# A change to a kernel

A Trainium2 kernel in Tile. Each change is traced through the code before it is run; then its result is given, and at the end why.

## The inputs

From the reference program:

~~~python
D_MODEL = 1024
BATCH = 1
SEQ = 1024
DEPTH = 2
CTX_LEN = 256
GRID_W = 64
D_MIX = D_MODEL
W_BR = D_MIX // 4
EPS = 1e-6
RW_HEAD = 64
RW_HEADS = W_BR // RW_HEAD
RW_DECAY_RANK = 64
RW_A_RANK = 64
RW_SHIFT = 3 * W_BR + 2 * RW_DECAY_RANK + 2 * RW_A_RANK
RW_COLS = RW_SHIFT + W_BR
RW_GN_EPS = 64e-5
S5_CH = 16
S5_GROUPS = W_BR // S5_CH
S5_P = 64
S5_COLS = 2 * W_BR
SSD_HEADDIM = 64
SSD_HEADS = W_BR // SSD_HEADDIM
SSD_NGROUPS = 2
SSD_N = 64
SSD_CONV = 5
SSD_CHUNK = 128
SSD_XBC = W_BR + 2 * SSD_NGROUPS * SSD_N
SSD_COLS = SSD_XBC + 2 * SSD_HEADS + W_BR
GLA_HEADS = 4
GLA_DK = (W_BR // 2) // GLA_HEADS
GLA_DV = W_BR // GLA_HEADS
GLA_RANK = 16
GLA_TAU = 16.0
GLA_CHUNK = 64
GLA_COLS = 2 * GLA_HEADS * GLA_DK + W_BR + 2 * GLA_RANK + W_BR
N_IN = RW_COLS + S5_COLS + SSD_COLS + GLA_COLS
kernel_name = 'hybrid_parallel_heads_rwkv7_s5_ssd_gla_dit'
_first_inputs = setup_inputs
_narrow_inputs = setup_inputs
~~~

The reference program's inputs, by name, type and shape:

~~~text
x: float32 [1, 1024, 1024]
c: float32 [1, 1024]
ctx: float32 [1, 256, 1024]
c_ctx: float32 [1024]
ada_w: float32 [2, 1024, 3072]
ada_b: float32 [2, 3072]
norm_pre: float32 [2, 1024]
norm_post: float32 [2, 1024]
w_in: float32 [2, 1024, 3368]
w_out: float32 [2, 1024, 1024]
rw_mu: float32 [2, 1024]
rw_w0: float32 [2, 2, 256]
rw_w2: float32 [2, 2, 64, 256]
rw_a0: float32 [2, 2, 256]
rw_a2: float32 [2, 2, 64, 256]
rw_kk: float32 [2, 256]
rw_ka: float32 [2, 256]
rw_rk: float32 [2, 4, 64]
rw_ln_w: float32 [2, 256]
rw_ln_b: float32 [2, 256]
s5_a_re: float32 [2, 2, 16, 64]
s5_a_im: float32 [2, 2, 16, 64]
s5_log_dt: float32 [2, 2, 16]
s5_b_re: float32 [2, 2, 16, 64, 16]
s5_b_im: float32 [2, 2, 16, 64, 16]
s5_c_re: float32 [2, 2, 16, 16, 64]
s5_c_im: float32 [2, 2, 16, 16, 64]
s5_d: float32 [2, 256]
s5_glu_w: float32 [2, 256, 256]
s5_glu_b: float32 [2, 256]
ssd_conv_w: float32 [2, 5, 512]
ssd_conv_b: float32 [2, 512]
ssd_dt_bias: float32 [2, 2, 4]
ssd_a_log: float32 [2, 2, 4]
ssd_d: float32 [2, 4]
ssd_norm: float32 [2, 256]
gla_g2: float32 [2, 2, 16, 128]
gla_gb: float32 [2, 2, 128]
gla_norm: float32 [2, 256]
~~~

## The kernel

This version passes the check below. Parts that the changes do not touch are left out, as marked.

~~~python
import functools
import itertools
import math
from contextlib import ExitStack
import numpy as np
import concourse.bass as bass
import concourse.tile as tile
from concourse import mybir
F32 = mybir.dt.float32
F32R = mybir.dt.float32r
I32 = mybir.dt.int32
AF = mybir.ActivationFunctionType
OP = mybir.AluOpType
PSUM = bass.MemoryType.PSUM
DRAM = bass.MemoryType.DRAM
L = 2
TX = 1024
TC = 256
NT = TX + TC
D = 1024
KD = D // 128
TS = NT + 8
EPS = 1e-6
GN_EPS = 64e-5
RWC = math.exp(-0.5)
XBLK = [(256, 512), (768, 512), (0, 256)]
BLK = [(0, 256), (256, 512), (768, 512)]
RW0, S50, SD0, GL0 = 0, 1280, 1792, 2568
def _r(a, n):
    return list(range(a, a + n))
CH_TILES = {
    "gq": _r(GL0, 128), "gk": _r(GL0 + 128, 128),
    "misc": _r(GL0 + 512, 32) + _r(SD0 + 512, 8),
    "sx0": _r(SD0, 128), "sx1": _r(SD0 + 128, 128), "sB": _r(SD0 + 256, 128), "sC": _r(SD0 + 384, 128),
    "u0": _r(S50, 128), "u1": _r(S50 + 128, 128),
# ... lines 36 to 42 left out
TOK_TILES = {
    "gv": _r(GL0 + 256, 256), "gg": _r(GL0 + 544, 256), "sz": _r(SD0 + 520, 256),
}
W_SLOTS = []
# ... lines 47 to 51 left out
W_IDX = {s: i for i, s in enumerate(W_SLOTS)}
PAR = {}
# ... lines 54 to 59 left out
NPAR = _o
MAT = {}
# ... lines 62 to 65 left out
NMAT = _o
# ... lines 67 to 72 left out
CON, ACON, RCON = {}, {}, {}
# ... lines 74 to 80 left out
def width(d):
    return sum(w for _, w in d.values())
def constants():
    cs = [np.zeros((128, width(d)), np.float32) for d in (CON, ACON, RCON)]
    def put(n, a):
        for c, d in zip(cs, (CON, ACON, RCON)):
            if n in d:
                o, w = d[n]
                c[:, o:o + w] = np.asarray(a, np.float32).reshape(128, w)
# ... lines 90 to 118 left out
def _cols(v):
    return np.ascontiguousarray(np.asarray(v).reshape(-1, 128).T)
def prep(i):
    g = {k: np.asarray(v) for k, v in i.items()}
    a = dict(zip(("con", "acon", "rcon"), constants()))
    i = np.arange(128)
    a["stri"] = np.concatenate([i[:, None] > i, i[:, None] < i], 1).astype(np.float32)
    a["hT"] = np.ascontiguousarray(np.concatenate([g["ctx"][0].T, g["x"][0].T], 1))
    a["cT"] = np.ascontiguousarray(np.stack([g["c"][0].reshape(KD, 128).T, g["c_ctx"].reshape(KD, 128).T], 2).reshape(128, 16))
    a["ada"] = np.ascontiguousarray(g["ada_w"].reshape(L, KD, 128, 3 * D))
    w = np.zeros((L, len(W_SLOTS), 128, 1024), np.float32)
    for n, cols in CH_TILES.items():
# ... lines 131 to 142 left out
        def put(n, v):
            o, c = PAR[n]
            par[l][:, o:o + c] = np.asarray(v).reshape(128, c)
# ... lines 146 to 165 left out
        def putm(n, v):
            o, c = MAT[n]
            mat[l][:, o:o + c] = v.reshape(128, c)
# ... lines 169 to 177 left out
        putm("gluw", g["s5_glu_w"][l].reshape(2, 128, 256).transpose(1, 0, 2))
        def puts(n, v):
            o, c = S5P[n]
            s5p[l][:v.shape[0], o:o + c] = v.reshape(v.shape[0], c)
        puts("ldt", np.repeat(g["s5_log_dt"][l], 64, axis=0))
        puts("are", g["s5_a_re"][l].transpose(0, 2, 1).reshape(128, 16))
        puts("aim", g["s5_a_im"][l].transpose(0, 2, 1).reshape(128, 16))
        puts("bre", g["s5_b_re"][l].transpose(0, 2, 1, 3).reshape(128, 256))
        puts("bim", g["s5_b_im"][l].transpose(0, 2, 1, 3).reshape(128, 256))
        puts("cre", g["s5_c_re"][l].transpose(0, 3, 1, 2).reshape(128, 256))
        puts("cim", g["s5_c_im"][l].transpose(0, 3, 1, 2).reshape(128, 256))
        puts("d", np.ascontiguousarray(g["s5_d"][l].reshape(16, 16).T))
    a["par"], a["mat"], a["s5p"] = par, mat, s5p
    return a
PA = dict(pc=2, ps=3, pz=1, pj=2)
PB = dict(pc=2, ps=3, pj=3)
PS = dict(px=2, pu=1, p5=1, pi=1, pb=2, ps=1)
PC = dict(pn=2, pj=5)
NT_, NQ_, NH_ = (8,11,6)
ORDER = (3, 2, 4, 1, 0)
SJ = (3,5,6,7,9,10,11)
MO = ('pqgsr', 'gsr')
RL = ('sm rp rl hp tp qp|re rx', 're hp tp qp rx|rp sm rl')
CL = ('oy oo ob|oa', 'oa oy oo|ob')
RA = "pvpv"
AA = "ppvv"
EG = dict(bk="aa", ad="pppp", dg="aaaa", bb="pp", b0="p", b1="v", tk="pp", am="p", ar="vp", sp="p", bt="aa")
RN = (3, 2, 10)
NF = 2
WB = (4, 6)
G1 = ("misc gk", "misc gk gq")
LE = "vvvv"
AL = "hp sm rp tp qp"
class K:
    def __init__(self, nc, tc, A, es):
        self.nc, self.tc, self.A = nc, tc, A
        self.cp = es.enter_context(tc.tile_pool(name="cp", bufs=1))
        self.con = self.cp.tile([128, width(CON)], F32, name="con")
        nc.sync.dma_start(out=self.con, in_=A["con"])
        self.dr = es.enter_context(tc.tile_pool(name="dr", bufs=1, space=DRAM))
        self.yd = [self.dr.tile([D, NT], F32, name=f"yd{l}") for l in range(L)]
        self.hd = self.dr.tile([D, NT], F32, name="hd")
        self.s5t, self.md, self.pars = {}, {}, {}
    def c(self, n):
        if n in CON:
            o, w = CON[n]
            return self.con[:, o:o + w]
        o, w = (RCON if self.rwkv else ACON)[n]
        return self.pcon[:, o:o + w]
    def load_con(self, rwkv):
        self.rwkv = rwkv
        d, n = (RCON, "rcon") if rwkv else (ACON, "acon")
        self.pcon = self.S(n, [128, width(d)])
        self.nc.sync.dma_start(out=self.pcon, in_=self.A[n])
        a, b = (MAT["w2"][0], NMAT) if rwkv else (0, MAT["w2"][0])
        self.mat, self.mat0 = self.S(n + "m", [128, b - a]), a
        self.nc.sync.dma_start(out=self.mat, in_=self.A["mat"][self.l, :, a:b])
    def pools(self, es, nts=0, nq=0, nh=0, left=(), right=(), **psum):
        self.npsum, self.nt, self.nq, self.nh = psum, nts, nq, nh
        pool = lambda n, **kw: es.enter_context(self.tc.tile_pool(name=n, bufs=1, reuse_waits="tile", **kw))
        for side, names in (("left", left), ("right", right)):
            for n in names:
                setattr(self, n, pool(n, side=side))
        self.where = {}
        self.pp = {t: pool("p_" + t, space=PSUM) for t in psum}
    def T(self, name, shape=(128, NT), dt=F32):
        return self.tp.tile(list(shape), dt, name=name, tag="T", bufs=self.nt)
    def Q(self, name, shape=(128, 512), dt=F32):
        return self.qp.tile(list(shape), dt, name=name, tag="Q", bufs=self.nq)
    def H(self, name, shape=(128, 4, 160), dt=F32):
        return self.hp.tile(list(shape), dt, name=name, tag="H", bufs=self.nh)
    def S(self, name, shape, dt=F32, bufs=1):
        return self.sm.tile(list(shape), dt, name=name, tag=name, bufs=bufs)
    def P(self, tag="ps"):
        return self.pp[tag].tile([128, 512], F32, name=tag, tag=tag, bufs=self.npsum[tag])
    def ring(self, name, shape, n):
        ts = [self.Q(name, shape) for _ in range(n)]
        for t in ts:
            self.nc.gpsimd.memset(t, 0.0)
        return itertools.cycle(ts)
    def put(self, out, in_):
        self.nc.scalar.dma_start(out=out, in_=in_)
    def mm(self, out, lhsT, rhs, start=True, stop=True):
        self.nc.tensor.matmul(out, lhsT, rhs, start=start, stop=stop, skip_group_check=True)
    def act(self, out, in_, f, bias=None, scale=None):
        kw = {}
        if bias is not None:
            kw["bias"] = bias
        if scale is not None:
            kw["scale"] = scale
        self.nc.scalar.activation(out=out, in_=in_, func=f, **kw)
    def tt(self, out, a, b, op, e="v"):
        (self.nc.vector if e == "v" else self.nc.gpsimd).tensor_tensor(out, a, b, op)
    def ts(self, out, a, s1, s2, op0, op1, e="v"):
        (self.nc.vector if e == "v" else self.nc.gpsimd).tensor_scalar(out, a, s1, s2, op0, op1)
    def stt(self, out, a, s, b, op0, op1):
        self.nc.vector.scalar_tensor_tensor(out, a, s, b, op0, op1)
    def load_par(self, l):
        self.pars[l] = self.cp.tile([128, NPAR], F32, name="par", tag="par", bufs=2)
        self.nc.sync.dma_start(out=self.pars[l], in_=self.A["par"][l])
    def p(self, n, i=0, w=1, l=None):
        o, c = PAR[n]
        return self.pars[self.l if l is None else l][:, o + i:o + i + w]
    def m(self, n):
        o, c = MAT[n]
        return self.mat[:, o - self.mat0:o - self.mat0 + c]
    def rsqrt(self, tag, in_, scale, eps):
        n, w = in_.shape[1], dict(qn=2, qs=5, qg=20).get(tag, 8)
        x, y, t = [self.cp.tile([128, w], F32, name=tag + v, tag=tag + v, bufs=2)[:, :n] for v in "xyt"]
        self.ts(x, in_, scale, eps, OP.mult, OP.add)
        self.ts(y.bitcast(I32), x.bitcast(I32), -0.5, 1597463007.0, OP.mult, OP.add)
        for _ in range(3):
            self.tt(t, y, y, OP.mult)
            self.stt(t, t, -0.5, x, OP.mult, OP.mult)
            self.stt(y, t, 1.5, y, OP.add, OP.mult)
        return y
    def head_norm(self, tag, ps, sq, scale, eps):
        n = sq.shape[1] // 128
        for j in range(n):
            self.mm(ps[:, 2 * j:2 * j + 2], sq[:, j * 128:(j + 1) * 128], self.c("bones")[:, ::64])
        y = self.rsqrt(tag, ps[:, :2 * n], scale, eps)
        for j in range(n):
            for h in range(2):
                self.mm(ps[64 * h:64 * h + 64, j * 128:(j + 1) * 128], y[:, 2 * j + h:2 * j + h + 1].to_broadcast([128, 64]), self.c("ident"))
    def y_out(self, Y, jobs, row, scale):
        for i in range(2):
            for j0 in range(jobs[0], jobs[-1] + 1, 4):
                js = [j for j in jobs if j0 <= j < j0 + 4]
                ps = self.P()
                for j in js:
                    self.nc.tensor.transpose(ps[:, (j - j0) * 128:(j - j0 + 1) * 128],
                                             Y[j // 5][:, j % 5, i * 128:(i + 1) * 128], self.c("ident"))
                n = 128 * len(js)
                yt = self.Q("yt")
                self.act(yt[:, :n], ps[:, :n], AF.Copy, scale=scale[i])
                self.put(self.yd[self.l][row + i * 128:row + (i + 1) * 128, j0 * 128:j0 * 128 + n], in_=yt[:, :n])
    def gla(self, src, outs):
        nc, c = self.nc, self.c
        t0 = 0 if outs else TC
        misc = src["misc"]
        ngb = self.S("ngb", [128, 2])
        self.ts(ngb, self.p("ggb", 0, 2), -1.0, None, OP.mult, OP.bypass)
        ES = []
        for d in range(2):
            e, s = self.T("g_e"), self.T("g_s")
            for b0, n in BLK:
                ps = self.P()
                self.mm(ps[:, :n], self.m("g2")[:, d * 128:(d + 1) * 128], misc[:, b0:b0 + n])
                self.act(e[:, b0:b0 + n], ps[:, :n], AF.Abs, bias=self.p("ggb", d))
                self.act(s[:, b0:b0 + n], ps[:, :n], AF.Relu, bias=ngb[:, d:d + 1], scale=-1.0)
# ... lines 328 to 334 left out
        gall, gs = self.S("gall", [128, 2, 20, 4]), self.S("g_gs", [128, 2, 20])
        k, q = src["gk"], src["gq"]
        for d in range(2):
            e, cs = ES[d]
# ... lines 339 to 344 left out
            mid, last = (32, 63) if d == 0 else (31, 0)
            cm = self.S("g_cm", [128, 20], bufs=2)
            em = self.S("g_em", [128, 20], bufs=2)
            nc.vector.tensor_copy(cm, c3[:, :, mid])
            self.act(em, cm, AF.Exp, scale=-1.0 / 16)
# ... lines 350 to 369 left out
        V = src["gv"]
        kring = self.ring("g_kp", [128, 2, 2, 128], 2)
        pring = self.ring("g_pa", [128, 4, 128], 2)
        Y = [self.T("g_Y", [128, 5, 256]) for _ in range(2)]
        St = Sp = None
        for s in range(20):
            ch = [s, 3 - s if s < 4 else 23 - s]
            jb = [x // 2 for x in ch]
            if s % 2 == 0:
                kp = next(kring)
                ps = self.P()
                for d in range(2):
# ... lines 382 to 386 left out
                if first and (outs or s >= 4):
                    for j in (jb if jb[0] != jb[1] else jb[:1]):
                        self.gla_pair(j, qe, ke, next(pring), V, Y)
            if s > 0 and (outs or s >= 4):
                ps = self.P("pc")[:, :256]
                for d in range(2):
                    r = 64 * (ch[d] % 2)
# ... lines 394 to 398 left out
            if s == 19:
                break
            ps = self.P("pc")[:, :128]
            for d in range(2):
                j, r = jb[d], ch[d] % 2
                for h in range(4):
                    self.mm(ps[32 * h:32 * h + 32, d * 64:(d + 1) * 64], kp[:, d, r, 32 * h:32 * h + 32], V[j // 5][:, j % 5, h * 64:(h + 1) * 64])
            cur = ps.rearrange("p (d v) -> p d v", d=2)
            Sd = self.S("g_Sd", [128, 2, 64], bufs=2)
            if Sp is not None:
                self.tt(Sd, cur, Sp, OP.add)
                cur = Sd
# ... lines 411 to 418 left out
        for h in range(2):
# ... lines 420 to 424 left out
            self.tt(s4, y4, y4, OP.mult, "p")
            ss = self.S("g_ss", [128, 20], bufs=2)
            nc.vector.tensor_reduce(ss[:, :4 * n], s4, mybir.AxisListType.X, OP.add)
            rs = self.rsqrt("qg", ss[:, :4 * n], 1.0 / 64, EPS)
# ... lines 429 to 449 left out
        ps = self.P()
# ... lines 451 to 453 left out
    def ssd(self, src, outs):
# ... lines 455 to 457 left out
        for i, nm in ((2, "sB"), (3, "sC"), (0, "sx0"), (1, "sx1")):
# ... lines 459 to 464 left out
            o = sx[nm] = self.T("s_x")
            self.act(o[:, 0:TC], a[:, 0:TC], AF.Silu)
            self.act(o[:, TC:], a[:, TC + 4:TC + 4 + TX], AF.Silu)
        x0, x1, B, C = [sx[n] for n in ("sx0", "sx1", "sB", "sC")]
# ... lines 469 to 472 left out
        ps = self.P()
        misc = src["misc"]
# ... lines 475 to 492 left out
        ps = self.P()
# ... lines 494 to 510 left out
        Y = [self.T("s_Y", [128, 5, 256]) for _ in range(2)]
# ... lines 512 to 571 left out
        self.y_out(Y, jobs, 512, [self.p("ssdn", i) for i in range(2)])
    def ssd_pair(self, j, B, C, cp, xt, stri, lap, dt, Y):
        nc, c = self.nc, self.c
        cj = C[:, j * 128:(j + 1) * 128]
        nc.scalar.copy(cp[0:64, 0, :], cj[0:64])
        nc.scalar.copy(cp[64:128, 1, :], cj[64:128])
        pc = self.P()
        self.mm(pc[:, :256], B[:, j * 128:(j + 1) * 128], cp.rearrange("p g t -> p (g t)"))
        ps = self.P()
# ... lines 581 to 597 left out
        ps = pc[:, 256:]
# ... lines 599 to 603 left out
        self.tt(y, ps, y, OP.add)
    def cmul(self, o_r, o_i, a_r, a_i, b_r, b_i, tmp, e="vv", conj=False):
        self.tt(o_r, a_r, b_r, OP.mult, e[0])
        self.tt(tmp[0], a_i, b_i, OP.mult, e[0])
        self.tt(o_r, o_r, tmp[0], OP.add if conj else OP.subtract, e[0])
        self.tt(o_i, a_i, b_r, OP.mult, e[1])
        self.tt(tmp[-1], a_r, b_i, OP.mult, e[1])
        self.tt(o_i, o_i, tmp[-1], OP.subtract if conj else OP.add, e[1])
    def s5_prep(self, l):
# ... lines 613 to 617 left out
        def par(n):
            o, w = S5P[n]
            return z0[:, NT - cut + o:][:, :w] if o < cut else z2[:, NT - NS5P + o:][:, :w]
        at = {id(z): 0 for z in (z0, z1, z2)}
        def sm(z, *shape):
            n = math.prod(shape)
            o = at[id(z)]
            at[id(z)] = o + n
            v = z[:, o:o + n]
            return v if len(shape) == 1 else v.rearrange("p (a b) -> p a b", b=shape[1])
# ... lines 628 to 669 left out
        are, aim = par("are"), par("aim")
# ... lines 671 to 687 left out
        def gb(a):
            return a.unsqueeze(2).to_broadcast([128, 16, 16])
# ... lines 690 to 712 left out
        st = [self.dr.tile([128, 8, 640], F32, name=f"s5t{l}{q}") for q in range(4)]
        kd = [self.dr.tile([16, 4, 272], F32, name=f"s5k{l}{q}") for q in range(4)]
        md = [self.dr.tile([8, 16, 4, 128], F32, name=f"s5m{l}{q}") for q in range(4)]
        self.s5t[l] = (st, md)
        for q in range(4):
            gs = slice(q * 4, q * 4 + 4)
            def put(i, t):
                f = t.rearrange("p a b -> p (a b)")
                nc.sync.dma_start(out=st[q][:, i, :f.shape[1]], in_=f)
# ... lines 722 to 724 left out
            W = [self.H(f"z_w{i}", sh4) for i in range(2)]
# ... lines 726 to 734 left out
            O = [self.H(f"z_o{i}", sh4) for i in range(2)]
# ... lines 736 to 784 left out
    def s5_jobs(self, outs):
# ... lines 786 to 790 left out
        yq = [self.dr.tile([8, 16, 8, 160], F32, name=f"yq{l}{hh}") for hh in range(2)]
        y = []
        def quarter(q):
            self.s5_quarter(self.fd[f"u{q // 2}"], q, st[q], md[q], yq[q // 2], c0, nk)
        def gelu(hh):
            yp = self.T("z_yp", [128, 8, 160])
            for g in range(8):
                nc.sync.dma_start(out=yp[g * 16:(g + 1) * 16, :, c0:], in_=yq[hh][:, :, g, c0:].rearrange("t c k -> c t k"))
            y.append(self.T("z_yy"))
            self.act(y[-1].rearrange("p (k t) -> p k t", t=8)[:, c0:], yp[:, :, c0:].rearrange("p t k -> p k t"), AF.Gelu_apprx_tanh)
# ... lines 801 to 818 left out
        P = functools.partial
        for at, f in zip(SJ, (P(quarter, 0), P(quarter, 1), P(gelu, 0), P(quarter, 2), P(quarter, 3), P(gelu, 1), gate)):
            jobs.setdefault(at, []).append(f)
        return jobs
    def s5_quarter(self, ud, q, st, md, yq, c0, nk):
        nc = self.nc
        g0 = q % 2 * 4
        def get(i, w=160):
            t = self.H("z_st", [128, 4, w])
            nc.sync.dma_start(out=t.rearrange("p a b -> p (a b)"), in_=st[:, i, :4 * w])
            return t
# ... lines 830 to 832 left out
        B = []
        for i in range(2):
            W = get(i, 128)
# ... lines 836 to 846 left out
        ec, es = get(4), get(5)
# ... lines 848 to 855 left out
        Z = [t0, B[1]]
# ... lines 857 to 864 left out
        X = []
# ... lines 866 to 873 left out
        M = self.H("z_M", [128, 4, 128])
        nc.sync.dma_start(out=M, in_=md.rearrange("s c g f -> (s c) g f"))
        O = [get(2 + i, 128) for i in range(2)]
# ... lines 877 to 887 left out
    def R(self, name, shape, bufs=1, dt=F32):
        return self.rpool(name).tile(list(shape), dt, name=name, tag=name, bufs=bufs)
    def rpool(self, name):
        return getattr(self, self.where.get(name, "rp"))
    def rzero(self, name, shape, n):
        if name not in self.rz:
            pool = self.rpool(name)
            ts = [pool.tile(list(shape), F32, name=f"{name}{i}", tag=f"{name}{i}", bufs=1) for i in range(n)]
            for t in ts:
                self.nc.gpsimd.memset(t, 0.0)
            self.rz[name] = itertools.cycle(ts)
        return next(self.rz[name])
    def copy(self, e, o, i):
        if e == "p":
            self.pcopy(o, i)
        else:
            (self.nc.scalar.copy if e == "a" else self.nc.vector.tensor_copy)(o, i)
    def pcopy(self, o, i):
        self.ts(o, i, 1.0, 0.0, OP.mult, OP.add, "p")
    def rm_put(self, i, t, a=0, b=NT):
        self.nc.sync.dma_start(out=self.rm[a // 128:b // 128, :, i, :].rearrange("k p t -> p k t"),
                               in_=t.rearrange("p (k t) -> p k t", t=128))
    def rw_proj(self, n, hi, lo, outs):
        kind = n[0] if n[0] in "rkv" else n
        j = {"r": 0, "k": 2, "v": 4, "wl": 6, "al": 7}[kind] + (int(n[1]) if kind in "rkv" else 0)
        mu, om = self.p("mu", j), self.omu[:, j:j + 1]
        W = self.weights(n)
        halo = prev = None
        for b, (b0, m) in enumerate(BLK):
            if kind == "r" and not outs and b == 0:
                continue
            f = self.proj_ps(W, hi[b], lo[b], m)
            self.late()
            o = self.R("i_o", [128, 512], 6)[:, :m]
            self.act(o, f, AF.Copy, scale=om)
            add = lambda v, g: self.stt(v, g, mu, v, OP.mult, OP.add)
            if b == 0:
                if kind in "rk":
                    add(o[:, 1:], f[:, :m - 1])
                else:
                    add(o[:, :m - 1], f[:, 1:])
            elif kind in "rk":
                v, g = [t.rearrange("p (r x) -> p r x", x=64) for t in (o, f)]
                a, c = (1, 0) if kind == "r" else (0, 1)
                add(v[:, :, a:64 - c], g[:, :, c:64 - a])
            elif kind == "v":
                add(o[:, 64:], f[:, :m - 64])
                if b == 2:
                    add(o[:, :64], halo)
                else:
                    halo = self.R("x_h", [128, 64], 2)
                    self.nc.scalar.copy(halo, f[:, m - 64:])
            else:
                add(o[:, :m - 64], f[:, 64:])
                if b == 2:
                    add(prev[:, BLK[1][1] - 64:], f[:, :64])
                    self.rw_mixed(n, kind, prev, BLK[1][0])
                else:
                    prev = o
                    continue
            self.rw_mixed(n, kind, o, b0)
# ... lines 949 to 957 left out
            def norm():
                ps = self.P("pj")[:, :m]
                self.head_norm("qk", ps, sq, 1.0, EPS)
                self.stt(sq, o, self.kkh[:, hp:hp + 1], ps, OP.mult, OP.mult)
                self.rm_put(RM[n] + 2, sq, b0, b0 + m)
            self.lates.append(norm)
    def late(self):
        for f in self.lates:
            f()
        self.lates.clear()
    def rw(self, outs, side={}):
        nc, c = self.nc, self.c
        self.rz = {}
        for p, ns in (("re", "in th a cs eP BK AD Ad N X Am tp Rm Bb"), ("rx", "AR A"), ("rl", "ks yt fin f0 yw")):
            self.where.update({"r_" + n: p for n in ns.split()})
        self.load_con(True)
        sc = self.S("r_sc", [128, 16], F32)
        okb, kah, w0h, a0h = sc[:, 0:2], sc[:, 2:4], sc[:, 4:8], sc[:, 8:12]
        self.ts(okb, self.p("ka", 0, 2), -0.5, 1.0, OP.mult, OP.add)
        self.ts(kah, self.p("ka", 0, 2), 0.5, None, OP.mult, OP.bypass)
        self.ts(w0h, self.p("w0", 0, 4), 0.5, None, OP.mult, OP.bypass)
        self.ts(a0h, self.p("a0", 0, 4), 0.5, None, OP.mult, OP.bypass)
        self.zero = self.S("r_z", [128, 512], mybir.dt.bfloat16)
        nc.gpsimd.memset(self.zero, 0.0)
        self.rsc = dict(okb=okb, kah=kah, w0=w0h, a0=a0h)
        self.ks, self.yt = {}, {}
        S = None
        Ws = [dict(w=w, bi=[w, 1 - w if w < 2 else 11 - w], need=outs or w >= 2) for w in range(10)]
        for i in range(10 + 4):
            for f in side.get(i, ()):
                f()
            for st in ORDER:
                k = i - st
                if not 0 <= k < 10:
                    continue
                W = Ws[k]
                if st == 0:
                    self.rw_elem(W)
                elif st == 1:
                    self.rw_pair(W)
                elif st == 2:
                    self.rw_inv(W)
                    self.rw_vals(W)
                elif st == 3:
                    S = self.rw_chain(W, S)
                else:
                    self.rw_out(W)
                    if W["need"] and not self.rw_first(W, 0):
                        self.rw_final(W["bi"])
    def rw_first(self, W, d):
        b = W["bi"][d]
        other = b if d == 1 else (1 - b if b < 2 else 11 - b)
        return other > W["w"]
    def rw_elem(self, W):
        nc, c = self.nc, self.c
        bi, sc, need = W["bi"], self.rsc, W["need"]
        X = []
# ... lines 1015 to 1020 left out
        for d in range(2):
            ps = self.P("ps").rearrange("p (m a t) -> p m a t", m=2, a=2)
            for i, (row, mat) in enumerate(((4, "w2"), (5, "a2"))):
                m = self.m(mat).rearrange("p (d f) -> p d f", d=2)
                for hp in range(2):
                    self.mm(ps[:, i, hp], m[:, d, hp * 128:(hp + 1) * 128], X[d][:, row])
            for i, (bias, o) in enumerate((("w0", th), ("a0", av))):
                for hp in range(2):
                    u = d * 2 + hp
                    self.act(o[:, d, hp], ps[:, i, hp], AF.Tanh, bias=sc[bias][:, u:u + 1], scale=0.5)
        cs = cst.rearrange("p a b t -> p (a b t)")
        eN = cst
# ... lines 1033 to 1041 left out
        PM = self.R("r_PM", [128, 2, 4], 4)
        self.pcopy(PM, eP[:, :, 64].rearrange("p (u s) -> p s u", s=2))
        t = th
        for hp in range(2):
            self.act(t[:, :, hp], av[:, :, hp], AF.Identity, bias=sc["okb"][:, hp:hp + 1], scale=sc["kah"][:, hp:hp + 1])
        AR = self.R("r_AR", [128, 2, 2, 2, 2, 64], 4)
        BK = self.R("r_BK", [128, 4, 2, 2, 64], 1)
# ... lines 1049 to 1053 left out
        for d in range(2):
# ... lines 1055 to 1059 left out
            if need:
# ... lines 1061 to 1066 left out
                else:
                    self.tt(k, kd, k, OP.add, "p")
        fl = lambda x: x.rearrange("p d a (b t) -> p (d a) b t", t=64)
        self.tt(BK[:, :, :, 0], fl(av), fl(eN), OP.mult, EG["b0"])
        self.tt(BK[:, :, :, 1], fl(t), fl(eN), OP.mult, EG["b1"])
        W.update(AR=AR, BK=BK, PM=PM)
    def rw_pair(self, W):
        nc, c = self.nc, self.c
        AR, BK, PM = W["AR"], W["BK"], W["PM"]
        A = self.R("r_A", [128, 2, 4, 2, 128], 3)
        n = 128 if W["need"] else 64
        for d in range(2):
# ... lines 1079 to 1082 left out
            for s in range(2):
                ps = self.P("pb")
                for hp in range(2):
                    self.mm(ps[:, hp * 256:(hp + 1) * 256], BK[:, d * 2 + hp, s].rearrange("p k t -> p (k t)"),
                            z[:, hp, s].rearrange("p h k t -> p (h k t)"))
                self.tt(A[:, s, 2 * d:2 * d + 2].rearrange("p u h f -> p (u h) f"), ps.rearrange("p (a f) -> p a f", a=4),
                        c("rm").unsqueeze(1).to_broadcast([128, 4, 128]), OP.mult)
# ... lines 1090 to 1103 left out
        AD = self.R("r_Ad", [128, 8, 32], 1)
# ... lines 1105 to 1108 left out
        W.update(A=A, A8=A8, Bt=Bt, AD=AD)
    def rw_inv(self, W):
# ... lines 1111 to 1117 left out
        N = Nt.rearrange("p (b f) -> p b f", b=2)[:, :, :512].rearrange("p b (i j) -> p b i j", j=32)
        X = Xt.rearrange("p (b f) -> p b f", b=2)[:, :, :128].rearrange("p b (i r) -> p b i r", r=8)
# ... lines 1120 to 1125 left out
        DT = self.R("r_DT", [128, 32, 8], 2)
        nc.vector.transpose(DT.rearrange("p (r d) u -> p r (d u)", d=4), Xt[:, :256].rearrange("p (i r) -> p r i", r=8))
        DN = self.R("r_DN", [128, 8, 32], 2)
        nc.vector.transpose(DN, DT.rearrange("p c u -> p u c"))
        qs = [slice(32 * q, 32 * q + 32) for q in range(4)]
        ps = self.P("pi")[:, :256].rearrange("p (u c) -> p u c", c=32)
# ... lines 1132 to 1136 left out
        ps = self.P("pi")[:, :256].rearrange("p (u c) -> p u c", c=32)
# ... lines 1138 to 1141 left out
        DN = self.R("r_DN", [128, 8, 32], 2)
        nc.vector.transpose(DN, DT.rearrange("p c u -> p u c"))
        TT = self.rzero("r_TT", [128, 8, 64], 2)
# ... lines 1145 to 1151 left out
        ps = self.P("pi")[:, :256].rearrange("p (u c) -> p u c", c=32)
# ... lines 1153 to 1157 left out
        ps = self.P("pi")[:, :256].rearrange("p (u c) -> p u c", c=32)
# ... lines 1159 to 1164 left out
    def rw_vals(self, W):
        nc, c = self.nc, self.c
        UV = self.rzero("r_UV", [128, 2, 4, 128], 1)
        ps = self.P("pi")
        for d in range(2):
            v = self.R("r_v", [128, 2, 128], 3)
            nc.sync.dma_start(out=v, in_=self.rm[W["bi"][d], :, 8:10, :])
            if d:
                vr = self.R("r_vr", [128, 2, 128])
                self.pcopy(vr, v[:, :, ::-1])
                v = vr
            for hp in range(2):
                nc.tensor.transpose(ps[:, (d * 2 + hp) * 128:(d * 2 + hp + 1) * 128], v[:, hp], c("ident"))
        for s in range(2):
            nc.scalar.copy(UV[64:128, s].rearrange("p u v -> p (u v)"), ps[64 * s:64 * s + 64])
        nc.gpsimd.memset(UV[0:64], 0.0)
        W.update(UV=UV)
    def rw_chain(self, W, S):
        nc = self.nc
        A, AR, Bt, TT, UV, PM = [W[n] for n in ("A", "AR", "Bt", "TT", "UV", "PM")]
# ... lines 1185 to 1188 left out
        for s in range(2):
            last = w == 9 and s == 1
            X = self.P("px").rearrange("p (u f) -> p u f", u=4)
            self.mm(X.rearrange("p u f -> p (u f)"), self.zero[:, 0:128], self.zero, True, False)
            for u in range(4):
                for h in range(2):
                    self.mm(X[0:64, u, hs[h]], A[:, s, u, h, 0:64], UV[:, s, u, hs[h]], False, False)
            if S is not None:
                for u in range(4):
                    ar = AR[:, u // 2, u % 2, s]
                    if need:
                        self.mm(X[:, u], ar.rearrange("p k t -> p (k t)"), S[:, u], False, False)
                    else:
                        self.mm(X[0:64, u], ar[:, 0], S[:, u], False, u == 3)
            rs = self.rzero("r_rs", [128, 4, 128], 2)
            nc.vector.tensor_copy(rs[0:64, :, 0:64], X[0:64, :, 0:64])
# ... lines 1205 to 1210 left out
            Sn = None
            if not last:
                X2 = self.P("pu").rearrange("p (u f) -> p u f", u=4)
                for u in range(4):
# ... lines 1215 to 1222 left out
            if need:
                for u in range(4):
                    for h in range(2):
                        self.mm(X[64:128, u, hs[h]], A[:, s, u, h, 64:128], UV[:, s, u, hs[h]], False, u == 3 and h == 1)
                for d in range(2):
                    o = yw[64:128, s] if d == 0 else yw[0:64, s]
                    nc.scalar.copy(o, X[64:128, 2 * d:2 * d + 2].rearrange("p u f -> p (u f)"))
            S = Sn
        return S
    def rw_out(self, W):
        nc, c, bi = self.nc, self.c, W["bi"]
        if not W["need"]:
            return
        b, first, yw = min(bi), self.rw_first(W, 0), W["yw"]
        ps = self.P().rearrange("p (s a d t) -> p s a d t", s=2, a=2, d=2)
        for s in range(2):
            for hp in range(2):
                self.mm(ps[:, s, hp].rearrange("p d t -> p (d t)"), yw[:, s, hp * 128:(hp + 1) * 128], c("IJ"))
        if first:
            self.yt[b] = self.R("r_yt", [128, 2, 2, 128], 4)
# ... lines 1243 to 1251 left out
    def rw_final(self, blocks):
        nc, c = self.nc, self.c
        fl = lambda x: x.rearrange("p b a t -> p (b a t)")
        bs = sorted(blocks)
        x = self.R("r_fin", [128, 2, 6, 128], NF)
        for i, b in enumerate(bs):
            nc.sync.dma_start(out=x[:, i], in_=self.rm[b, :, 6:12, :])
        y, q = self.yt[bs[0]], self.ks[bs[0]]
        for hp in range(2):
            self.stt(q[:, :, hp], q[:, :, hp], self.p("rk", hp), x[:, :, hp], OP.mult, OP.mult)
        ps = self.P()
        self.mm(ps, c("bones"), fl(q))
        v4 = lambda p: p.rearrange("p (b a t) -> p b a t", b=2, a=2)
        self.tt(q, v4(ps), x[:, :, 2:4], OP.mult)
        ps = self.P()
        self.mm(ps, c("bones"), fl(y))
        self.stt(fl(y), ps, -1.0 / 64, fl(y), OP.mult, OP.add)
        sq = self.R("r_f0", [128, 2, 2, 128])
        self.tt(sq, y, y, OP.mult, "p")
        ps = self.P()
        self.head_norm("qf", ps, fl(sq), 1.0 / 64, GN_EPS)
        rs = v4(ps)
        for hp in range(2):
            self.stt(y[:, :, hp], y[:, :, hp], self.p("lnw", hp), rs[:, :, hp], OP.mult, OP.mult)
            self.stt(y[:, :, hp], y[:, :, hp], self.p("lnb", hp), q[:, :, hp], OP.add, OP.add)
        self.tt(y, y, x[:, :, 4:6], OP.mult, "p")
        for i, b in enumerate(bs):
            nc.sync.dma_start(out=self.yd[self.l][0:256, b * 128:(b + 1) * 128].rearrange("(a p) t -> p a t", p=128), in_=y[:, i])
    def ada(self, l, part):
        nc = self.nc
        sc = self.S("a_c", [128, 16])
        nc.sync.dma_start(out=sc, in_=self.A["cT"])
        self.act(sc, sc, AF.Silu)
        nn, nt = (2, 2) if part == 0 else (1, 4)
        md = self.cp.tile([128, nn, 8, 2], F32, name=f"md{part}", tag=f"md{part}", bufs=2)
        src = self.A["ada"][l, :, :, part * 2048:part * 2048 + nn * 1024].rearrange("k p (n m) -> k p n m", n=nn)
        sel = self.c("ident").rearrange("p (q c) -> p q c", c=32)[:, :, 0:2]
        for s in range(8 // nt):
            ms = slice(nt * s, nt * s + nt)
            par = lambda o, w: self.p(o[0], o[1], 8 * w, l).rearrange("p (n m) -> p n m", m=8)[:, :, ms].unsqueeze(3).to_broadcast([128, w, nt, 2])
            ps = self.P("pj")
            for k in range(KD):
                w = self.R("i_o", [128, 512], 6)
                nc.sync.dma_start(out=w.rearrange("p (n m) -> p n m", n=nn), in_=src[k, :, :, 128 * nt * s:128 * nt * (s + 1)])
                for q in range(4):
                    self.mm(ps[32 * q:32 * q + 2, :128], sc[:, k * 2:k * 2 + 2], w[:, 128 * q:128 * q + 128], k == 0, k == KD - 1)
            row = self.R("i_o", [128, 512], 6)[:, :128]
            nc.gpsimd.memset(row, 0.0)
            for q in range(4):
                (nc.vector.tensor_copy if q % 2 else nc.scalar.copy)(row[32 * q:32 * q + 2], ps[32 * q:32 * q + 2, :128])
            pt = self.P("pj")[:, :8]
            self.mm(pt, row, sel)
            m = md[:, :, ms]
            self.tt(m, pt.rearrange("p (n t c) -> p n t c", n=nn, c=2), par(("ada_b", part * 16), nn), OP.add)
            if part == 0:
                self.stt(m[:, 1:2], m[:, 1:2], 1.0, par(("npre", 0), 1), OP.add, OP.mult)
            else:
                self.tt(m, m, par(("npost", 0), 1), OP.mult)
        self.md[l, part] = md.rearrange("p n m c -> p (n m) c")
    def prenorm(self, h, hi, lo):
        nc, md = self.nc, self.md[0, 0]
        for b, (b0, n) in enumerate(BLK):
            j = 1 if b == 0 else 0
            for o in range(0, n, 256):
                v = slice(o, o + 256)
                sqs, xs = [], []
                for g in range(2):
                    x = self.T("n_x", [128, 4, 256])
                    nc.sync.dma_start(out=x, in_=h[g * 512:(g + 1) * 512, b0 + o:b0 + o + 256].rearrange("(k p) t -> p k t", p=128))
                    for k in range(0, 4, 2):
                        sq = self.Q("n_sq", [128, 2, 256])
                        self.act(sq, x[:, k:k + 2], AF.Square)
                        sqs += [sq[:, 0], sq[:, 1]]
                    xs.append(x)
                ps = self.norm(sqs, "ps")
                rs = self.Q("n_rs", [128, 256])
                nc.scalar.copy(rs, ps)
                for g, x in enumerate(xs):
                    self.tt(x, x, (ps, rs)[g].unsqueeze(1).to_broadcast([128, 4, 256]), OP.mult, "vp"[g])
                for g, x in enumerate(xs):
                    for k in range(4 * g, 4 * g + 4):
                        if k % 2:
                            self.ts(x[:, k % 4], x[:, k % 4], md[:, 8 + k, j:j + 1], md[:, k, j:j + 1], OP.mult, OP.add)
                        else:
                            self.act(x[:, k % 4], x[:, k % 4], AF.Identity, bias=md[:, k, j:j + 1], scale=md[:, 8 + k, j:j + 1])
                    ho = hi[b][:, 4 * g:4 * g + 4, v]
                    nc.vector.tensor_copy(ho, x)
                    self.tt(lo[b][:, 4 * g:4 * g + 4, v], x, ho.bitcast(F32), OP.subtract, "vp"[g])
    def norm(self, sqs, tag):
        ps = self.P(tag)
        for j in range(2):
            for q, s in enumerate(sqs):
                self.mm(ps[:, j:j + 1], s[:, j * 128:(j + 1) * 128], self.c("ones")[:, 0:1], q == 0, q == len(sqs) - 1)
        y = self.rsqrt("qn", ps[:, :2], 1.0 / D, EPS)
        ps = ps[:, 256:]
        for j in range(2):
            self.mm(ps[:, j * 128:(j + 1) * 128], y[:, j:j + 1].to_broadcast([128, 128]), self.c("ident"))
        return ps
    def split(self, stage, name, shape, bufs, src, e="v"):
        hi, lo = [self.R(name + s, shape, bufs, F32R) for s in "hl"]
        n = shape[1] // 512
        for i in range(n):
            v = slice(i * 512, (i + 1) * 512)
            w = self.R(stage, [128, 512], 2)
            self.nc.sync.dma_start(out=w, in_=src[:, v])
            self.nc.scalar.copy(hi[:, v], w)
            self.tt(lo[:, v], w, hi[:, v].bitcast(F32), OP.subtract, e)
        return hi, lo
    def wload(self, name, half):
        return [self.split("i_w", "i_w", [128, 512], WB[self.l], self.A["win"][self.l, W_IDX[(name, half)], :, g * 512:(g + 1) * 512]) for g in range(2)]
    def weights(self, name):
        return [[w.rearrange("p (k m) -> p k m", k=4) for w in x] for x in self.wload(name, 0)]
    def proj_ps(self, ws, hi, lo, n):
        ps = self.P("pj")[:, :n]
        i = 0
        for g in range(2):
            for q, x in ((0, hi), (0, lo), (1, hi)):
                for k in range(4 * g, 4 * g + 4):
                    self.mm(ps, ws[g][q][:, k % 4], x[:, k], i == 0, i == 3 * KD - 1)
                    i += 1
        return ps
    def proj(self, names, hi, lo, t0=0):
        nc, l = self.nc, self.l
        names = names.split()
        W = [self.weights(name) for name in names]
        for name in names:
            if name in ("u0", "u1"):
                self.fd[name] = self.dr.tile([8, 16, 8, 160], F32, name=f"f_{name}{l}")
            elif not name.startswith("rwg"):
                self.fd[name] = self.dr.tile([128, NT], F32, name=f"f_{name}{l}")
        for b, (b0, n) in enumerate(BLK):
            for name, w in zip(names, W):
                if b0 < t0 and name not in ("misc", "gk"):
                    continue
                ps = self.proj_ps(w, hi[b], lo[b], n)
                o = self.R("i_o", [128, 512], 6)
                fd = self.fd.get(name)
                if name in ("u0", "u1"):
                    v = o[:, :n].rearrange("p (s k) -> p s k", s=8)
                    nc.scalar.copy(v, ps.rearrange("p (k s) -> p s k", s=8))
                    self.put(fd.rearrange("g c s k -> (g c) s k")[:, :, b0 // 8:(b0 + n) // 8], v)
                    continue
                if name in ("s5g0", "s5g1", "rwg0", "rwg1"):
                    self.act(o[:, :n], ps, AF.Silu)
                else:
                    nc.scalar.copy(o[:, :n], ps)
                if name.startswith("rwg"):
                    self.rm_put(RM[name], o[:, :n], b0, b0 + n)
                else:
                    self.put(fd[:, b0:b0 + n], o[:, :n])
    def proj_tok(self, name, hi, lo, j0=0):
# ... lines 1403 to 1406 left out
        fd = self.fd[name] = self.dr.tile([10, 128, 256], F32, name=f"f_{name}{self.l}")
        for j in range(j0, 10, 2):
            o = self.R("i_o", [128, 512], 6)
            ps = self.P("pj")
            for q in range(2):
                b = 0 if j < 2 else 1 if j < 6 else 2
                t = (j + q) * 128 - BLK[b][0]
                i = 0
                for wi, x in ((0, hi), (0, lo), (1, hi)):
                    for k in range(KD):
                        self.mm(ps[:, q * 256:(q + 1) * 256], x[b][:, k, t:t + 128], ws[k // 2][wi][:, k % 2], i == 0, i == 3 * KD - 1)
                        i += 1
            self.act(o, ps, AF.Copy if name == "gv" else AF.Silu)
            self.put(fd[j:j + 2].rearrange("j p c -> p j c"), o.rearrange("p (j c) -> p j c", j=2))
    def load(self, name, t0=0):
# ... lines 1422 to 1440 left out
    def out_proj(self, l, h, dst, hi=None, lo=None):
# ... lines 1442 to 1444 left out
        W = []
# ... lines 1446 to 1448 left out
        for b in (0, 2, 3, 1, 4) if hi else (2, 3, 1, 4):
# ... lines 1450 to 1462 left out
            for m in range(0, 8, 2):
                ps = self.P("pj")
                for q in range(2):
                    wh, wl = W[m + q]
# ... lines 1467 to 1497 left out
                    ho, lw = [v[bb][:, k, t:t + 256] for v in (hi, lo)]
                    self.act(ho, o[:, k], AF.Identity, bias=md[:, k, j:j + 1])
                    self.stt(lw, o[:, k], md[:, k, j:j + 1], ho.bitcast(F32), OP.add, OP.subtract)
    def hn_tiles(self, es, side):
        hn = es.enter_context(self.tc.tile_pool(name="hn", bufs=1, side=side, reuse_waits="tile"))
        return [[hn.tile([128, KD, n], F32R, name=f"{s}{b}", tag=f"{s}{b}", bufs=1) for b, (_, n) in enumerate(BLK)] for s in ("hi", "lo")]
    def project(self, l, hi, lo, h):
        outs = l == 0
        t0 = 0 if outs else TC
        self.l, self.fd, self.lates = l, {}, []
        self.rm = self.dr.tile([10, 128, 12, 128], F32, name=f"rm{l}")
        with ExitStack() as es:
            if l == 0:
                self.pools(es, NT_, NQ_, NH_, left=AL.split(), **PA)
            else:
                self.pools(es, NT_, NQ_ + 3, left=("tp", "qp", "sm"), right=("rp",), **PB)
            if l == 0:
                self.load_par(0)
                self.ada(0, 0)
                if "P" in MO[0]:
                    self.load_con(False)
                    self.s5_prep(0)
                self.prenorm(h, hi, lo)
            if "P" not in MO[l]:
                self.load_con(False)
            small = self.S("omu", [128, 10])
            self.omu, self.kkh = small[:, 0:8], small[:, 8:10]
            self.ts(self.omu, self.p("mu", 0, 8), -1.0, 1.0, OP.mult, OP.add)
            self.ts(self.kkh, self.p("kk", 0, 2), 0.5, None, OP.mult, OP.bypass)
            def gla():
                if G1[l] == "misc gk":
                    self.proj("gq", hi, lo, t0)
                self.proj_tok("gv", hi, lo)
                self.proj_tok("gg", hi, lo, t0 // 128)
                self.gla(Lazy(self, t0), outs)
            def ssd():
                for n in ("sB", "sC", "sx0", "sx1"):
                    self.proj(n, hi, lo)
                self.proj_tok("sz", hi, lo, t0 // 128)
                self.ssd(Lazy(self, t0), outs)
            def rw():
                for n in ("k0", "k1", "wl", "al", "r0", "r1", "v0", "v1"):
                    self.rw_proj(n, hi, lo, outs)
            self.proj(G1[l], hi, lo, t0)
            for n in MO[l]:
                if n == "p":
                    if l == 0:
                        self.s5_prep(0)
                if n == "q":
                    if l + 1 < L:
                        self.s5_prep(l + 1)
                if n in "gsr":
                    {"g": gla, "s": ssd, "r": rw}[n]()
            for n in ("u0", "u1"):
                self.proj(n, hi, lo)
            for n in ("s5g0", "s5g1", "rwg0", "rwg1"):
                self.proj(n, hi, lo, t0)
            if l + 1 < L:
                self.load_par(l + 1)
                for a in ((l, 1), (l + 1, 0), (l + 1, 1)):
                    self.ada(*a)
RM = {n: i for i, n in enumerate(("k0", "k1", "kk0", "kk1", "wl", "al", "r0", "r1", "v0", "v1", "rwg0", "rwg1"))}
class Lazy:
    def __init__(self, k, t0):
        self.k, self.t0, self.got = k, t0, {}
    def __getitem__(self, n):
        if n not in self.got:
            self.got[n] = self.k.load(n, self.t0 if n in ("gq", "gg", "sz") else 0)
        return self.got[n]
def body(nc, tc, A, out):
    with ExitStack() as es:
        k = K(nc, tc, A, es)
        src = [A["hT"], k.hd]
        dst = [lambda b0, n: k.hd[:, b0:b0 + n], lambda b0, n: out[:, b0 - TC:b0 - TC + n]]
        hs = ExitStack()
        hn = k.hn_tiles(hs, "right")
        for l in range(L):
            k.project(l, *hn, src[l])
            hs.close()
            with ExitStack() as ps:
                left, right = [x.split() for x in RL[l].split("|")]
                k.pools(ps, *RN, left, right, **PS)
                k.rw(l == 0, k.s5_jobs(l == 0))
            with ExitStack() as ps:
                if l + 1 < L:
                    hn = k.hn_tiles(hs, "left")
                left, right = [x.split() for x in CL[l].split("|")]
                k.pools(ps, left=left, right=right, **PC)
                k.out_proj(l, src[l], dst[l], *(hn if l + 1 < L else ()))
def kernel(**inputs):
    import concourse.bacc as bacc
    from concourse.bass_utils import run_bass_kernel_spmd
    a = prep(inputs)
    nc = bacc.Bacc("TRN2", target_bir_lowering=False, num_devices=1)
    A = {n: nc.dram_tensor("in_" + n, v.shape, mybir.dt.from_np(v.dtype), kind="ExternalInput").ap() for n, v in a.items()}
    out = nc.dram_tensor("out_0", [D, TX], F32, kind="ExternalOutput").ap()
    with tile.TileContext(nc, schedule_with_timeline_sim=True) as tc:
        body(nc, tc, A, out)
    r = run_bass_kernel_spmd(nc, [{"in_" + n: v for n, v in a.items()}], core_ids=[0])
    return np.ascontiguousarray(r.results[0]["out_0"].T).reshape(1, TX, D)
~~~

## The check

Each version is built for the chip and then run in the instruction-level simulator with its race detector on. The run must end, and the outputs must be finite and agree with the reference within bounds. A version can fail by a data race, a semaphore race, a deadlock, NaN or inf, wrong values, a read of memory that it has not written, or a refusal by the build. The simulator fills memory that was never written with NaN and refuses most reads of bytes that still belong to an earlier tile. Tile gives a tile its slot at its first write; tiles of one tag take their slots in the order in which the code first writes them, while other ready work may be reordered; a deadlock over slots is found when the kernel is built.

## Change 1, to the kernel above

~~~diff
--- before.py
+++ after.py
@@ -190,13 +190,12 @@
     a["par"], a["mat"], a["s5p"] = par, mat, s5p
     return a
 PA = dict(pc=2, ps=3, pz=1, pj=2)
-PB = dict(pc=2, ps=3, pj=3)
 PS = dict(px=2, pu=1, p5=1, pi=1, pb=2, ps=1)
 PC = dict(pn=2, pj=5)
 NT_, NQ_, NH_ = (8,11,6)
 ORDER = (3, 2, 4, 1, 0)
 SJ = (3,5,6,7,9,10,11)
-MO = ('pqgsr', 'gsr')
+MO = 'pgsr'
 RL = ('sm rp rl hp tp qp|re rx', 're hp tp qp rx|rp sm rl')
 CL = ('oy oo ob|oa', 'oa oy oo|ob')
 RA = "pvpv"
@@ -204,8 +203,8 @@
 EG = dict(bk="aa", ad="pppp", dg="aaaa", bb="pp", b0="p", b1="v", tk="pp", am="p", ar="vp", sp="p", bt="aa")
 RN = (3, 2, 10)
 NF = 2
-WB = (4, 6)
-G1 = ("misc gk", "misc gk gq")
+WB = (4, 4)
+G1 = ("misc gk", "misc gk")
 LE = "vvvv"
 AL = "hp sm rp tp qp"
 class K:
@@ -1277,11 +1276,15 @@
         self.tt(y, y, x[:, :, 4:6], OP.mult, "p")
         for i, b in enumerate(bs):
             nc.sync.dma_start(out=self.yd[self.l][0:256, b * 128:(b + 1) * 128].rearrange("(a p) t -> p a t", p=128), in_=y[:, i])
+    def ada_in(self):
+        self.sc = self.cp.tile([128, 16], F32, name="a_c", tag="a_c", bufs=1)
+        self.nc.sync.dma_start(out=self.sc, in_=self.A["cT"])
+        self.act(self.sc, self.sc, AF.Silu)
+    def adas(self, l):
+        for a in ((l, 1), (l + 1, 0), (l + 1, 1)):
+            yield from self.ada(*a)
     def ada(self, l, part):
-        nc = self.nc
-        sc = self.S("a_c", [128, 16])
-        nc.sync.dma_start(out=sc, in_=self.A["cT"])
-        self.act(sc, sc, AF.Silu)
+        nc, sc = self.nc, self.sc
         nn, nt = (2, 2) if part == 0 else (1, 4)
         md = self.cp.tile([128, nn, 8, 2], F32, name=f"md{part}", tag=f"md{part}", bufs=2)
         src = self.A["ada"][l, :, :, part * 2048:part * 2048 + nn * 1024].rearrange("k p (n m) -> k p n m", n=nn)
@@ -1307,6 +1310,7 @@
                 self.stt(m[:, 1:2], m[:, 1:2], 1.0, par(("npre", 0), 1), OP.add, OP.mult)
             else:
                 self.tt(m, m, par(("npost", 0), 1), OP.mult)
+            yield
         self.md[l, part] = md.rearrange("p n m c -> p (n m) c")
     def prenorm(self, h, hi, lo):
         nc, md = self.nc, self.md[0, 0]
@@ -1510,16 +1514,18 @@
             if l == 0:
                 self.pools(es, NT_, NQ_, NH_, left=AL.split(), **PA)
             else:
-                self.pools(es, NT_, NQ_ + 3, left=("tp", "qp", "sm"), right=("rp",), **PB)
+                self.pools(es, NT_, NQ_, NH_, left=("tp", "qp", "sm"), right=("rp", "hp"), **PA)
             if l == 0:
                 self.load_par(0)
-                self.ada(0, 0)
-                if "P" in MO[0]:
-                    self.load_con(False)
-                    self.s5_prep(0)
+                self.ada_in()
+                for _ in self.ada(0, 0):
+                    pass
                 self.prenorm(h, hi, lo)
-            if "P" not in MO[l]:
-                self.load_con(False)
+                self.load_par(1)
+                pieces = self.adas(0)
+            else:
+                pieces = iter(())
+            self.load_con(False)
             small = self.S("omu", [128, 10])
             self.omu, self.kkh = small[:, 0:8], small[:, 8:10]
             self.ts(self.omu, self.p("mu", 0, 8), -1.0, 1.0, OP.mult, OP.add)
@@ -1538,24 +1544,16 @@
             def rw():
                 for n in ("k0", "k1", "wl", "al", "r0", "r1", "v0", "v1"):
                     self.rw_proj(n, hi, lo, outs)
+                    next(pieces, None)
             self.proj(G1[l], hi, lo, t0)
-            for n in MO[l]:
-                if n == "p":
-                    if l == 0:
-                        self.s5_prep(0)
-                if n == "q":
-                    if l + 1 < L:
-                        self.s5_prep(l + 1)
-                if n in "gsr":
-                    {"g": gla, "s": ssd, "r": rw}[n]()
+            for n in MO:
+                {"p": lambda: self.s5_prep(l), "g": gla, "s": ssd, "r": rw}[n]()
             for n in ("u0", "u1"):
                 self.proj(n, hi, lo)
             for n in ("s5g0", "s5g1", "rwg0", "rwg1"):
                 self.proj(n, hi, lo, t0)
-            if l + 1 < L:
-                self.load_par(l + 1)
-                for a in ((l, 1), (l + 1, 0), (l + 1, 1)):
-                    self.ada(*a)
+            for _ in pieces:
+                pass
 RM = {n: i for i, n in enumerate(("k0", "k1", "kk0", "kk1", "wl", "al", "r0", "r1", "v0", "v1", "rwg0", "rwg1"))}
 class Lazy:
     def __init__(self, k, t0):
~~~

### Trace

1. The hunks, in order.
- `PB` is removed. Both layers' projection phase now uses `PA`: PSUM tags pc, ps, pz, pj.
- `MO` becomes one string, 'pgsr'.
- `WB` goes to (4, 4), the bufs of tags `i_wh` and `i_wl`, each [128, 512] F32R. `G1[1]` drops "gq".
- New `ada_in` writes `self.sc` (pool `cp`, tag a_c, [128, 16]). New generator `adas`.
- `ada` reads `self.sc` and yields after each `s` trip. It touches tags pj, `i_o` (6 slots), md0, md1 and par.
- The layer 1 pools become `NQ_`, `NH_`, with `hp` on the right and `PA`.
- `load_par(1)` moves to just after `prenorm`. `load_con(False)` becomes unconditional.
- `rw` calls `next(pieces, None)` after each `rw_proj`.
- `s5_prep(l)` runs in its own layer. The leftover pieces are drained at the end of `project`.

2. PSUM banks. `PA` gives 2+3+1+2 = 8 tiles of [128, 512] fp32. The Trainium skill, page "PSUM — Partial Sum Buffer", gives 8 banks of 2 KiB per partition, so this fits exactly. In layer 1, pj drops from 3 slots to 2. Does anything hold three pj tiles? `proj_ps` takes one, which `nc.scalar.copy(o[:, :n], ps)` or `act` drains. In `rw_proj`, `f` is written first; `self.late()` then takes a second in `norm`, read by `stt(sq, o, ..., ps, ...)`, which does not need a third. The peak is two.

3. Weight slots in layer 1. Each name costs two `split` calls, so two `i_wh` and two `i_wl` tiles. `proj` loads all names first and keeps them across the three blocks. "misc gk" needs 4 of each, and `WB[1]` = 4. The three-name call that needed 6 is gone. "gq" is now projected by `if G1[l] == "misc gk": self.proj("gq", hi, lo, t0)`, which is true for both layers. With t0 = 256, block 0 is skipped, and `Lazy` loads "gq" from `self.t0`, so the unwritten columns 0..255 are not requested. `proj_tok` indexes `ws[k // 2]` for k = 0..7, four pairs, which matches 4; its loading lines are left out.

4. SBUF space in layer 1, per partition.
- Q goes from 14 to 11 slots of 2048 B: −6144.
- `i_wh` and `i_wl` lose 2 slots each: −8192.
- H adds 6 × 4 × 160 × 4 B = +15360.
- Net change: +1024 B, plus 64 B because `a_c` now sits in `cp` for the whole kernel.

The pool set tp, qp, sm, rp, hp with counts (8, 11, 6) and WB 4 now equals layer 0's by size. The `hn` pool is 2 × 8 × 1280 × 4 = 81920 B in both layers. What differs is the side: `hn` is left in layer 1 and right in layer 0. The full total depends on tiles in left-out lines and cannot be formed. The growth is small.

5. `s5_prep(1)` moved into layer 1. It needs `self.hp` (`self.H(f"z_w{i}", sh4)`), which is now in `right`, and `self.nh` = 6. Tag pz appears in no printed `P` call. It is present in `PA` and was absent from `PB`, and it is now available either way. Its result `self.s5t[l] = (st, md)` is consumed by `s5_jobs` after `project(l)` returns, so it is written before use. `load_con(False)` precedes it, so `self.c` resolves to `ACON`. Most of its body is left out; the printed parts take `l` as an argument.

6. `self.sc`. It is written by the DMA and the in-place Silu before `ada(0, 0)`, and afterwards only read as lhsT `sc[:, k * 2:k * 2 + 2]`. Silu is applied once to the raw values, as each old call did on its own fresh load. The `cp` pool lives until the end of `body`.

7. Tag par, bufs 2. `pars[0]` and `pars[1]` take one slot each, and no third load exists. `adas(0)` reads `self.p(..., l)` with l = 1 only in pieces issued after `load_par(1)`.

8. Counting pieces.
- `ada(0, 1)`: nt = 4, so 2 trips.
- `ada(1, 0)`: nt = 2, so 4 trips.
- `ada(1, 1)`: 2 trips.

That makes 8 yields for 8 names.

| After | Piece | Side effect |
|---|---|---|
| k0 | (0,1) s=0 | |
| k1 | (0,1) s=1 | |
| wl | (1,0) s=0 | first sets `md[0, 1]` |
| al, r0, r1 | (1,0) s=1..3 | |
| v0 | (1,1) s=0 | first sets `md[1, 0]` |
| v1 | (1,1) s=1 | |

`self.md[1, 1]` is assigned after the last yield, and `for _ in pieces: pass` runs that line. All entries exist before `out_proj`. Tags md0 and md1 each hold two tiles in two slots. In layer 1, `iter(())` yields nothing.

9. Tag `i_o` under the interleave. Can a slot be waiting on a reader that comes later in the code? Each piece allocates 8 `w` tiles and one `row`, nine tiles through six slots. The deferred closure `norm` reads `o`: `self.stt(sq, o, self.kkh[:, hp:hp + 1], ps, OP.mult, OP.mult)`. Its `RM[n] + 2` maps k0 and k1 to kk0 and kk1, so it serves the k names. It is only appended by `self.lates.append(norm)`. It is issued by `self.late()` in the next block, after `f = self.proj_ps(...)`. For k0, block 2, it is issued in `rw_proj("k1")`, after the piece. So k0's last `o`, and possibly `sq`, whose allocation is left out, stays live during the piece.

10. Does that live tile block the piece? A slot is given at first write from the free slots. Each `w` is released after its four matmuls into `ps`, and `row` after `self.mm(pt, row, sel)`. With one or two slots held, at least four remain to cycle. The piece's matmuls need nothing from `norm`.

A strict rotation of slots would make one of the piece's `w` tiles wait for `o`. That wait ends only if `norm` can run, and `norm` needs a pj tile written after the piece's `ps`, `pt` and k1's `f`. `ps` cannot finish without that `w`, so that would be a cycle. The stated rule orders first writes and does not tie a tile to a fixed slot, so the printed lines give no such cycle.

11. Tag pj in the same window, with 2 slots. k0's last `f` is released after `act` and `add`. The piece takes `ps`, then `pt`. `pt` needs only one free slot, and `ps` is released once the four copies into `row` finish. Then k1's `f` and `norm`'s `ps` follow as a pair. No third tile is live.

Both ScalarE and VectorE read `ps[32 * q:32 * q + 2]`, in different quadrants, under Tile's semaphores. The four groups set `k == 0` on separate quadrants, so they do not clear each other's bits.

12. The other names and the last `late`. `prev` and `halo` are consumed inside their own `rw_proj`. The last k closure is issued in `rw_proj("wl")`, so none is left pending at the end. The removed blocks held no manual waits.

13. Weighing. No fault is certain from the printed lines. The riskiest new access is the nine-tile `i_o` run while k0's or k1's `o` waits for `norm`. `self.R("i_o", [128, 512], 6)` closes it, with six slots against one or two held and each `w` freed by its own matmuls. The residual risks are a slot deadlock there and a space refusal in layer 1, which grows by about 1 KiB. The forecast is a pass.

Verdict before the run: it passes the check (chance of passing: 66 in 100).

### Result

The version passed the check.

## Why change 1 passed

A near version deadlocked:

~~~text
DeadlockException: Deadlock detected!
Tile i_w_13521 (needed by I-13522, InstDMACopy from kernel.py::1360) is waiting for a slot of tag 'i_w' (without tag= or offset=, a tile's tag is its name) of pool 'rp' (bufs=2); all of that tag's slots are held by i_w_12676, i_w_12682.
Tile i_wh_12674 (needed by I-12678, InstTensorCopy from kernel.py::1361) is waiting for a slot of tag 'i_wh' (without tag= or offset=, a tile's tag is its name) of pool 'rp' (bufs=4); all of that tag's slots are held by i_wh_12650, i_wh_12656, i_wh_12662, i_wh_12668.
If the tiles on a line above must be live at the same time, raise bufs= for their tag or give some of them another tag.
[cut]
~~~

From that version to this one:

~~~diff
--- before.py
+++ after.py
@@ -205,5 +205,5 @@
 NF = 2
 WB = (4, 4)
-G1 = ("misc gk", "misc gk gq")
+G1 = ("misc gk", "misc gk")
 LE = "vvvv"
 AL = "hp sm rp tp qp"
~~~

The tightest place is the pair `WB` and `G1`. The rule comes from the code: `W = [self.weights(name) for name in names]` loads every name before the block loop, each name takes two `i_wh` and two `i_wl` tiles, and each tile is read until the last block. So `proj` needs 2 × names ≤ `WB[l]`. With `G1 = ("misc gk", "misc gk")` that is 4 against 4. The line `if G1[l] == "misc gk":` then projects "gq" in a call of its own.

The near version kept "misc gk gq" in layer 1, which needs 6 tiles against 4 slots. In its message the fifth tile, i_wh_12674, waits on four holders, i_wh_12650 to i_wh_12668, likely those of misc and gk. Those are freed only by the block 2 matmuls. The pj tiles of block 2 are first written after the block 1 tile of gq, which needs the fifth weight tile, and this likely closes the cycle; the printed part of the message does not name pj. The `i_w` line follows from it: both staging tiles, likely those of gq, stay held until they are copied into `hi`, so I-13522 cannot load.

The original kernel had the same three-name call, protected by `WB = (4, 6)`. Behaviour on the chip: not run.

The trace in hindsight. Step 3 decided it: two names need 4 slots per tag and `WB[1]` is 4, the count that the near version broke. Step 13 ranked the `i_o` run as riskiest, while the deadlock shown lies in the weight slots. The result settles three doubts: the nine `i_o` tiles pass the held `o` without a cycle (step 10), two pj slots suffice (steps 2 and 11), and layer 1 fits after growing by 1024 + 64 B (step 4). Resting on left-out lines: the `proj_tok` loads (step 3), the space total (step 4), pz and `s5_prep` (step 5), `sq` and the names that `norm` serves (steps 9 and 12).

To carry over. When a change lowers `bufs` for a tag, count at every call site the tiles of that tag that are loaded before a loop and read in its last trip, and check that the count still fits.
